# A change to a kernel

A Trainium2 kernel in Tile. Each change is traced through the code before it is run; then its result is given, and at the end why.

## The inputs

From the reference program:

~~~python
D_MODEL = 1024
BATCH = 1
SEQ = 2048
DEPTH = 2
DEC_BATCH = 1
DEC_SEQ = 32
PAST_LEN = 4096
CHUNK = 64
N_A_LAYERS = DEPTH // 2
N_B_LAYERS = DEPTH - N_A_LAYERS
A_HEADS = 8
A_DK = 128
A_DV = 128
A_QK = A_HEADS * A_DK
A_VW = A_HEADS * A_DV
CONV_W = 4
CONV_DIM = 2 * A_QK + A_VW
A_IN = CONV_DIM + A_VW + 2 * A_HEADS
B_Q_HEADS = 16
B_KV_HEADS = 4
B_GROUP = B_Q_HEADS // B_KV_HEADS
B_HD = 64
B_QW = B_Q_HEADS * B_HD
B_KVW = B_KV_HEADS * B_HD
B_IN = 2 * B_QW
WINDOW = 128
WINDOW_CHUNKS = WINDOW // CHUNK
ROPE_DIMS = B_HD // 4
ROPE_THETA = 500000.0
DN_ALPHA = (2 * DEPTH) ** 0.25
DN_BETA = (8 * DEPTH) ** -0.25
LN_EPS = 1e-5
RMS_EPS = 1e-6
kernel_name = 'yoco_gdn_swa_sink_stream_step'
_drawn_inputs = setup_inputs
def setup_inputs(seed: int = 0) -> dict:
    key = jax.random.key(seed)
    ks = jax.random.split(key, 24)
    def nrm(k, shape, scale):
        return jax.random.normal(k, shape, jnp.float32) * scale
    cache_rows = min(WINDOW, PAST_LEN)
    dt = jnp.exp(jax.random.uniform(ks[9], (N_A_LAYERS, A_HEADS), jnp.float32,
                                    minval=math.log(1e-3), maxval=math.log(1e-1)))
    return {
        'x_prompt': nrm(ks[0], (BATCH, SEQ, D_MODEL), 1.0),
        'x_sample': nrm(ks[1], (DEC_BATCH, DEC_SEQ, D_MODEL), 1.0),
        'state_delta': nrm(ks[2], (N_A_LAYERS, DEC_BATCH, A_HEADS, A_DK, A_DV), A_DK ** -0.5),
        'state_conv': nrm(ks[3], (N_A_LAYERS, DEC_BATCH, CONV_W - 1, CONV_DIM), 1.0),
        'cache_k': nrm(ks[4], (DEC_BATCH, cache_rows, B_KV_HEADS, B_HD), 1.0),
        'cache_v': nrm(ks[5], (DEC_BATCH, cache_rows, B_KV_HEADS, B_HD), 1.0),
        'a_w_in': nrm(ks[6], (N_A_LAYERS, D_MODEL, A_IN), D_MODEL ** -0.5),
        'a_conv_w': nrm(ks[7], (N_A_LAYERS, CONV_W, CONV_DIM), CONV_W ** -0.5),
        'a_log': jnp.log(jax.random.uniform(ks[8], (N_A_LAYERS, A_HEADS), jnp.float32, minval=1.0, maxval=16.0)),
        'a_dt_bias': dt + jnp.log(-jnp.expm1(-dt)),
        'a_norm_w': 1.0 + nrm(ks[10], (N_A_LAYERS, A_DV), 0.02),
        'a_w_out': nrm(ks[11], (N_A_LAYERS, A_VW, D_MODEL), (A_VW ** -0.5) * DN_BETA),
        'a_ln_g': 1.0 + nrm(ks[12], (N_A_LAYERS, D_MODEL), 0.02),
        'a_ln_b': nrm(ks[13], (N_A_LAYERS, D_MODEL), 0.02),
        'b_w_kv': nrm(ks[14], (D_MODEL, 2 * B_KVW), D_MODEL ** -0.5),
        'b_w_in': nrm(ks[15], (N_B_LAYERS, D_MODEL, B_IN), D_MODEL ** -0.5),
        'b_sinks': nrm(ks[16], (N_B_LAYERS, B_Q_HEADS), 0.5),
        'b_w_out': nrm(ks[17], (N_B_LAYERS, B_QW, D_MODEL), (B_QW ** -0.5) * DN_BETA),
        'b_ln_g': 1.0 + nrm(ks[18], (N_B_LAYERS, D_MODEL), 0.02),
        'b_ln_b': nrm(ks[19], (N_B_LAYERS, D_MODEL), 0.02),
    }
def setup_inputs(seed=0):
    import zlib
    import numpy as np
    out = dict(_drawn_inputs(seed))
    spreads = {}
    factors = {'a_norm_w': 8.0,
     'a_ln_g': 2.879,
     'a_ln_b': 2.677,
     'b_sinks': 64.0,
     'b_ln_g': 8.416,
     'b_ln_b': 8.252}
    for name, (base, spread) in spreads.items():
        noise = np.random.default_rng([zlib.crc32(name.encode()), seed]).standard_normal(out[name].shape)
        drawn = base * np.exp(spread * noise) if base else spread * noise
        out[name] = __import__('jax').numpy.asarray(drawn.astype(out[name].dtype))
    for name, factor in factors.items():
        out[name] = (out[name] * factor).astype(out[name].dtype)
    return out
~~~

## The kernel

This version passes the check below. Parts that the changes do not touch are left out, as marked.

~~~python
import itertools
import math
from contextlib import ExitStack
import numpy as np
import concourse.bass as bass
import concourse.tile as tile
from concourse import mybir
F32 = mybir.dt.float32
F32R = mybir.dt.float32r
I32 = mybir.dt.int32
AF = mybir.ActivationFunctionType
ALU = mybir.AluOpType
# ... lines 13 to 16 left out
NP = 2048
NS = 32
NT = NP + NS
TB = 416
NB = NT // TB
KC = D // 128
H = 8
# ... lines 24 to 27 left out
NTT = 17
def new_pool(tc, es, name, bufs=1, space=None, side=None):
# ... lines 30 to 35 left out
def fetch_weights(nc, pool, src, queue=None):
    raw = pool.tile([128, KC, 128], F32, tag="w_raw", name="w_raw", bufs=1)
    (queue or nc.sync).dma_start(raw[:], src)
    return raw
def split_fetched(nc, pool, raw, sub):
    hi = pool.tile([128, KC, 128], F32R, tag="w_hi", name="w_hi")
    lo = pool.tile([128, KC, 128], F32R, tag="w_lo", name="w_lo")
    nc.scalar.copy(hi[:], raw[:])
    sub.tensor_tensor(out=lo[:], in0=raw[:], in1=hi[:], op=ALU.subtract)
    return hi, lo
def split_weights(nc, pool, src, sub):
    return split_fetched(nc, pool, fetch_weights(nc, pool, src), sub)
def split_acts(nc, res, b, raws, sub):
    h = res.tile([128, KC, TB], F32R, tag=f"act_hi{b}", name=f"act_hi{b}")
    l = res.tile([128, KC, TB], F32R, tag=f"act_lo{b}", name=f"act_lo{b}")
    for s, raw in raws:
        nc.scalar.copy(h[:, s, :], raw)
        sub.tensor_tensor(out=l[:, s, :], in0=raw, in1=h[:, s, :], op=ALU.subtract)
    return h, l
def project(nc, ps, w, x):
    (hi, lo), (xh, xl) = w, x
    for k in range(KC):
        nc.tensor.matmul(ps, hi[:, k, :], xh[:, k, :], start=(k == 0), stop=False)
        nc.tensor.matmul(ps, hi[:, k, :], xl[:, k, :], start=False, stop=False)
        nc.tensor.matmul(ps, lo[:, k, :], xh[:, k, :], start=False, stop=(k == KC - 1))
        if k % 2 == 1:
            yield 1.13
UNITS = [("v", 0), ("k", 0)] + [(c, j) for j in range(4) for c in "qz"]
SLOTS = ("P1", "P2", "P3", "P4", "P5", "P6", "P7", "P8")
SOURCES = {"v": "w_v", "k": "w_k", "q": "b_w_q", "z": "b_w_z"}
def presplit(nc, pool, I, T):
    V = nc.vector
    def put(src, dst):
        hl = pool.tile([128, 2, 256], F32R, tag="pre_hl", name="pre_hl", bufs=4)
        nc.scalar.copy(hl[:, 0], src)
        V.tensor_tensor(out=hl[:, 1], in0=src, in1=hl[:, 0], op=ALU.subtract)
        nc.sync.dma_start(dst, hl[:].bitcast(F32))
    def outer(i, name, k):
        raw = pool.tile([128, 4, 256], F32, tag="pre_raw", name="pre_raw")
        nc.sync.dma_start(raw[:], I[name][k].rearrange("p (s c) -> p s c", s=4))
        for q in range(4):
            put(raw[:, q], T["wo"][i, k, :, :, q * 256:q * 256 + 256])
            yield
    def unit(n, m):
        kind, j = UNITS[n]
        raw = pool.tile([128, 2, 2, 256], F32, tag="pre_raw", name="pre_raw")
        for c in range(2):
            w = I[SOURCES[kind]][2 * j + c].rearrange("p (h m k) c -> p h m (k c)", h=2, m=2)
            nc.sync.dma_start(raw[:, c], w[:, :, m, :])
        a11, a12, a21, a22 = (raw[:, c, h] for c in range(2) for h in range(2))
        s1, s2 = (pool.tile([128, 256], F32, tag="pre_" + t, name=t) for t in ("s1", "s2"))
        def sum(out, a, b, op):
            V.tensor_tensor(out=out, in0=a, in1=b, op=op)
        def to(slot, src):
            put(src, T["w2"][n, SLOTS.index(slot), :, :, m * 256:m * 256 + 256])
        sum(s1[:], a21, a22, ALU.add)
        to("P1", a11)
        yield
        to("P2", a12)
        yield
        to("P8", a21)
        yield
        to("P4", a22)
        yield
        sum(a21, a11, a21, ALU.subtract)
        to("P5", s1[:])
        yield
        sum(s2[:], s1[:], a11, ALU.subtract)
        to("P7", a21)
        yield
        sum(a12, a12, s2[:], ALU.subtract)
        to("P6", s2[:])
        yield
        to("P3", a12)
        yield
    for k in range(KC):
        yield from outer(0, "a_w_out", k)
    for n in range(len(UNITS)):
        for m in range(2):
            yield from unit(n, m)
    for k in range(KC):
        yield from outer(1, "b_w_out", k)
def block_parts(b):
    lo, hi = b * TB, (b + 1) * TB
    if hi <= NP:
        return [(0, TB, lo)]
    return [(0, NP - lo, lo), (NP - lo, TB, NP)]
def drain(gen):
    for _ in gen:
# ... lines 125 to 131 stand in the diff
        self.ppl = new_pool(tc, left, "p1_psl", 2, PSUM, side="left")
        self.resr = new_pool(tc, right, "p1_resr", 1, side="right")
        self.big = new_pool(tc, mid, "p1_big", 2, side="right")
        self.one = one = new_pool(tc, mid, "p1_one", 1, side="right")
        self.ppr = new_pool(tc, right, "p1_psr", 4, PSUM, side="right")
        self.pt = new_pool(tc, mid, "p1_pt", 2, PSUM, side="right")
        self.turn = 0
        self.convw = one.tile([128, 24, 4], F32, tag="convw", name="convw")
        self.convs = one.tile([128, 24, 3], F32, tag="convs", name="convs")
        self.convo = one.tile([128, 24, 6], F32, tag="convo", name="convo")
        self.sel = one.tile([128, 4, 128], F32, tag="sel", name="sel")
        self.nwh = self.resl.tile([128, 1], F32, tag="nwh", name="nwh")
        raw = one.tile([128, KC, 16], F32, tag="th", name="wab_raw")
        wab = one.tile([128, KC, 32], F32, tag="parts", name="wab")
        nc.scalar.dma_start(raw[:], I["w_ab"])
        nc.gpsimd.memset(wab[:, :, 16:32], 0.0)
        nc.vector.tensor_copy(wab[:, :, 0:16], raw[:])
        self.fold = one.tile([128, 16], F32, tag="fold", name="fold")
# ... lines 150 to 180 stand in the diff
    def qkv(self):
        nc, I, T, G, big, one = self.nc, self.I, self.T, self.G, self.big, self.one
        G["triu"] = one.tile([128, 128], F32, tag="triu", name="triu")
        nc.sync.dma_start(G["triu"][:], I["triu"])
        G["ones"] = one.tile([128, 128], F32, tag="ones", name="ones")
        nc.gpsimd.memset(G["ones"][:], 1.0)
        gtmp = one.tile([128, 8, NTT, H], F32, tag="gtmp", name="gtmp")
# ... lines 188 to 206 stand in the diff
        for i in range(24):
            kind, h = i // 8, i % 8
            if i < 2:
                R = Rs[i]
            else:
                w = split_weights(nc, self.wp, I["w_in"][i], nc.gpsimd)
                R = self.row(i)
                if i == 23:
                    gate = self.split_gate(nc.gpsimd)
                    first = next(gate)
                for b in range(NB):
                    self.block(R, w, b)
                if i == 23:
                    next(gate)
                    self.gate = itertools.chain([first, None], gate)
            due += 224 / 20 if i >= 4 else 0
            while due >= 1 or i == 23:
                due -= 1
                if next(early, self) is self:
                    break
            nc.gpsimd.tensor_copy(self.convo[:, i, 0:3], R[:, NP:NP + 3])
            nc.gpsimd.tensor_copy(self.convo[:, i, 3:6], R[:, NT + 3:NT + 6])
            y = ys[i] if i < 2 else big.tile([128, NT + 3], F32, tag="y", name="y")
            self.conv(y, R, i, 3 * TB if i < 2 else 0, NT + 3)
            th = one.tile([128, NT + 3], F32, tag="th", name="th")
            nc.scalar.activation(th[:], y[:], AF.Tanh, scale=0.5)
            nc.vector.scalar_tensor_tensor(out=y[:], in0=th[:], scalar=1.0, in1=y[:], op0=ALU.add, op1=ALU.mult)
            dst = T["qkv"[kind]]
            nc.sync.dma_start(dst[0:NTT - 1, :, h, :].rearrange("t p k -> p t k"),
                              y[:, 0:NP].rearrange("p (t k) -> p t k", k=128))
            nc.scalar.dma_start(dst[NTT - 1, :, h, 0:NS], y[:, NP + 3:NP + 3 + NS])
            if kind == 2:
                continue
            nc.scalar.activation(th[:, 0:NP], y[:, 0:NP], AF.Square)
            nc.scalar.activation(th[:, NP:NT], y[:, NP + 3:NP + 3 + NS], AF.Square)
            nc.vector.transpose(R[:, 0:NT], th[:, 0:NT])
            nc.vector.tensor_reduce(out=parts[:, h, :], in_=R[:, 0:NT].rearrange("p (c j) -> p c j", j=32),
                                    axis=AX.X, op=ALU.add)
            if h == 7:
                norms(nc, G, parts, self.sel, kind, one, self.pt)
        nc.sync.dma_start(self.O["conv"][:, :, :], self.convo[:])
    def conv(self, y, R, i, a, z):
        self.nc.scalar.activation(y[:, a:z], R[:, a:z], AF.Copy, scale=self.convw[:, i, 0:1])
        for j in range(1, 4):
            self.nc.vector.scalar_tensor_tensor(out=y[:, a:z], in0=R[:, a + j:z + j], scalar=self.convw[:, i, j:j + 1],
                                                in1=y[:, a:z], op0=ALU.mult, op1=ALU.add)
    def row(self, i):
        R = self.big.tile([128, NT + 6], F32, tag="R", name="R")
        self.nc.gpsimd.memset(R[:, 0:3], 0.0)
# ... lines 256 to 263 stand in the diff
    def z(self, blocks, heads, pool, tags, ps, weights, lag=False):
        nc = self.nc
        late = None
        for h in heads:
            w = next(weights)
            for b in blocks:
                p = ps()
                yield from project(nc, p[:, :TB], w, self.x[b])
                th = pool.tile([128, TB], F32, tag=tags[0], name="zth")
                z = pool.tile([128, TB], F32, tag=tags[1], name="z")
                nc.scalar.activation(th[:], p[:, :TB], AF.Tanh, scale=0.5)
                if late:
                    nc.scalar.dma_start(*late)
                nc.vector.tensor_scalar(out=z[:], in0=p[:, :TB], scalar1=self.nwh[:, 0:1], scalar2=None, op0=ALU.mult)
                nc.vector.scalar_tensor_tensor(out=z[:], in0=th[:], scalar=1.0, in1=z[:], op0=ALU.add, op1=ALU.mult)
                store = self.T["z"][h, :, b * TB:(b + 1) * TB], z[:]
                if lag:
                    late = store
                else:
                    nc.sync.dma_start(*store)
                if b == blocks[0]:
                    next(weights)
        if late:
            nc.scalar.dma_start(*late)
    def split_gate(self, sub):
        def fetch(h):
            return fetch_weights(self.nc, self.wp, self.I["w_in"][24 + h])
        w = split_fetched(self.nc, self.wp, fetch(0), sub)
        raw = fetch(1)
        for h in range(8):
            yield w
            if h < 7:
                for t, d in zip(w, self.T["wz"][h]):
                    self.nc.sync.dma_start(d, t[:].rearrange("p k c -> p (k c)").bitcast(F32))
                w = split_fetched(self.nc, self.wp, raw, sub)
                raw = fetch(h + 2) if h < 6 else None
            else:
                self.last, self.next = w, self.kept(0)
            yield
    def kept(self, h):
        w = [self.wp.tile([128, KC, 128], F32R, tag=t, name=t) for t in ("w_hi", "w_lo")]
        for t, d, q in zip(w, self.T["wz"][h], (self.nc.sync, self.nc.scalar)):
            q.dma_start(t[:].rearrange("p k c -> p (k c)").bitcast(F32), d)
        return w
    def kept_gate(self):
        yield
        yield self.last
        yield
        w = self.next
        for h in range(7):
            ahead = self.kept(h + 1) if h < 6 else None
            yield w
            yield
            w = ahead
    def left_ps(self):
        return self.ppl.tile([128, 512], F32, tag="ps", name="ps")
def gates(nc, I, T, G, abT, gtmp, one, pt):
    V = nc.vector
    def bcast(ap):
        return ap.unsqueeze(1).to_broadcast([128, NTT, H])
    al = one.tile([128, H], F32, tag="g_al", name="g_al")
    nc.scalar.dma_start(al[:], I["a_log"].partition_broadcast(128))
    dtb = one.tile([128, H], F32, tag="g_dt", name="g_dt")
    nc.scalar.dma_start(dtb[:], I["dt_bias"].partition_broadcast(128))
    nc.scalar.activation(al[:], al[:], AF.Exp)
    x, e, s, r, w, gc = (gtmp[:, i] for i in range(2, 8))
    V.tensor_tensor(out=x, in0=abT[:, :, 0:8], in1=bcast(dtb), op=ALU.add)
    V.scalar_tensor_tensor(out=e, in0=x, scalar=-1.0, in1=x, op0=ALU.mult, op1=ALU.min)
    nc.scalar.activation(e, e, AF.Exp)
    V.tensor_scalar(out=s, in0=e, scalar1=2.0, scalar2=None, op0=ALU.add)
    V.reciprocal(out=s, in_=s)
    V.tensor_tensor(out=s, in0=s, in1=e, op=ALU.mult)
    V.tensor_tensor(out=w, in0=s, in1=s, op=ALU.mult)
    V.tensor_scalar(out=r, in0=w, scalar1=1.0 / 15.0, scalar2=None, op0=ALU.mult)
    for c in (13, 11, 9, 7, 5, 3):
        V.scalar_tensor_tensor(out=r, in0=r, scalar=1.0 / c, in1=w, op0=ALU.add, op1=ALU.mult)
    V.tensor_scalar(out=r, in0=r, scalar1=1.0, scalar2=2.0, op0=ALU.add, op1=ALU.mult)
    V.tensor_tensor(out=r, in0=r, in1=s, op=ALU.mult)
    V.scalar_tensor_tensor(out=r, in0=x, scalar=0.0, in1=r, op0=ALU.max, op1=ALU.add)
    V.scalar_tensor_tensor(out=r, in0=r, scalar=-1.0, in1=bcast(al), op0=ALU.mult, op1=ALU.mult)
    nc.gpsimd.memset(G["ekd"][:, NTT - 1, :], 0.0)
    nc.scalar.activation(w, abT[:, :, 8:16], AF.Exp, scale=-1.0)
    V.tensor_scalar(out=w, in0=w, scalar1=1.0, scalar2=None, op0=ALU.add)
    V.reciprocal(out=G["cc"], in_=w)
    ps = pt.tile([128, 512], F32, tag="tp", name="g_ps")
    n0 = (NTT - 1) * H
# ... lines 350 to 354 left out
    nc.gpsimd.memset(gc[:, NTT - 1, :], 0.0)
# ... lines 356 to 362 left out
    nc.scalar.activation(G["ekd"][:, 0:NTT - 1, :], gl[:, 0:NTT - 1, :], AF.Exp)
    nc.scalar.activation(G["ekd"][:32, NTT - 1, :], gl[:32, NTT - 1, :], AF.Exp)
    V.tensor_scalar(out=G["ngc"][:], in0=gc, scalar1=-1.0, scalar2=None, op0=ALU.mult)
    for t in range(NTT):
        n = min(128, NT - t * 128)
        tp = pt.tile([128, 512], F32, tag="tp", name="tp")
        nc.tensor.transpose(tp[:H, :n], gc[:n, t, :], G["ident"][:n, :n])
        row = one.tile([H, 128], F32, tag="g_row", name="g_row", bufs=2)
        V.tensor_copy(row[:, :n], tp[:H, :n])
        nc.scalar.dma_start(T["gcum"][t, :, :n], row[:, :n])
# ... lines 373 to 392 left out
def norms(nc, G, parts, sel, kind, one, pt):
    V = nc.vector
    ps = pt.tile([128, 512], F32, tag="tp", name="n_ps")
    pv = ps[:, 0:H * NTT].rearrange("p (h t) -> p h t", h=H)
    for c in range(4):
        m = NTT if c == 0 else NTT - 1
        nc.tensor.matmul(pv[:, :, 0:m], sel[:, c, :], parts[:, :, c::4], start=(c == 0), stop=(c == 3))
    w = H * NTT
# ... lines 401 to 413 left out
def rsqrt_power(nc, G, pool, x, n, w, tag, small=0.0):
# ... lines 415 to 423 left out
class Delta:
    SPLIT = 25
    def __init__(self, tc, es, I, O, T, G):
        self.nc, self.I, self.O, self.T, self.G = tc.nc, I, O, T, G
        nc = tc.nc
        R = "right"
        self.one = one = new_pool(tc, es, "d_one", 1, side=R)
        self.two = new_pool(tc, es, "d_two", 2, side=R)
        self.four = new_pool(tc, es, "d_four", 4, side=R)
        self.sml = new_pool(tc, es, "d_sml", 1, side=R)
        self.keep = self.two
        self.pa = new_pool(tc, es, "d_pa", 2, PSUM, side=R)
        self.pb = new_pool(tc, es, "d_pb", 1, PSUM, side=R)
        self.pc = new_pool(tc, es, "d_pc", 2, PSUM, side=R)
        self.pd = new_pool(tc, es, "d_pd", 1, PSUM, side=R)
# ... lines 439 to 459 left out
    def load(self, ch, name, halves=(0, 1)):
        nc, T, n = self.nc, self.T, ch.n
        ts = slice(ch.t0, ch.t0 + n)
        pool, tag, bufs = (self.sml, "vz", 5) if name in "vz" else (self.four, name, 5 if name == "q" else 4)
        tiles = ch.__dict__.setdefault(name, [])
        for q in halves:
            hs = slice(q * 4, q * 4 + 4)
# ... lines 467 to 472 left out
            tiles.append(t)
    def decays(self, ch):
        nc, V, G = self.nc, self.nc.vector, self.G
        n, ti = ch.n, ch.ti
        ch.E = []
        for q in range(2):
# ... lines 479 to 481 left out
            ch.E.append(E)
# ... lines 483 to 488 left out
    def lower(self, ch):
# ... lines 490 to 493 left out
        for q in range(2):
            hs = slice(q * 4, q * 4 + 4)
# ... lines 496 to 500 left out
        for b in range(n // 32):
            bs = slice(32 * b, 32 * b + 32)
            nc.scalar.copy(nb[bs], ch.npr[bs, :, bs])
        ch.L = self.two.tile([128, 32, 32], F32, tag="L", name="L")
        ch.Tt = self.keep.tile([128, 32, 8], F32, tag="Tt", name="Tt")
        nc.scalar.copy(ch.Tt[:n], self.tinit[:n])
# ... lines 507 to 523 left out
    def turn_k(self, ch):
        nc, G, n = self.nc, self.G, ch.n
        ch.kd = []
        for q in range(2):
# ... lines 528 to 534 left out
            ch.kd.append(kd)
            yield
    def turn_v(self, ch):
        nc, G, n = self.nc, self.G, ch.n
        ch.vn = []
        for q in range(2):
# ... lines 541 to 546 left out
            ch.vn.append(vn)
            yield
    def inside(self, ch):
        nc, V, n = self.nc, self.nc.vector, ch.n
        ch.at = []
        for q in range(2):
            kt, qt, E = ch.k[q], ch.q[q], ch.E[q]
            at = self.four.tile([128, 4, 128], F32, tag="at", name="at")
# ... lines 555 to 558 left out
            ch.at.append(at)
# ... lines 560 to 580 left out
    def invert(self, ch):
# ... lines 582 to 585 left out
        pairs = [(slice(r, r + 32), slice(r + 32, r + 64)) for r in (0, 64)]
# ... lines 587 to 594 left out
        for b in (0, 1):
            bs = slice(32 * b, 32 * b + 32)
            nc.scalar.copy(ta[bs, :, bs], tcf[bs])
# ... lines 598 to 604 left out
        nc.scalar.copy(ta[t0, :, s0], up[t0, :, 0:32])
# ... lines 606 to 612 left out
        low, high = slice(0, 64), slice(64, 128)
# ... lines 614 to 616 left out
        nc.scalar.copy(ta[high, 0:4], y2p[high, 0:4])
        nc.scalar.copy(self.yb[:], y2p[low, 4:8])
        for b in (2, 3, 0, 1):
            bs = slice(32 * b, 32 * b + 32)
            nc.scalar.copy(u[bs, :, bs], ucp[bs])
# ... lines 622 to 637 left out
    def changes(self, ch):
        nc, n = self.nc, ch.n
        ch.vs = []
        for q in range(2):
# ... lines 642 to 645 left out
            nc.scalar.copy(vs[:n], vp[:n])
            ch.vs.append(vs)
            yield
    def seen(self, ch):
# ... lines 650 to 652 left out
        for q in range(2):
            op = self.pd.tile([128, 4, 128], F32, tag="op", name="op")
            for j in range(4):
                nc.tensor.matmul(op[:n, j, :], ch.q[q][:, j, :n], self.S[q][:, j, :], start=(j == 0), stop=False,
                                 skip_group_check=True)
            yield
            for j in range(4):
                nc.tensor.matmul(op[:n, j, :], ch.at[q][:n, j, :n], ch.vs[q][:n, j, :], start=False, stop=(j == 3),
                                 skip_group_check=True)
            o = self.two.tile([128, 4, 128], F32, tag="o", name="o")
            ch.o.append(o)
            nc.scalar.copy(o[:n], op[:n])
            yield
    def advance(self, ch):
        nc, V, G, n = self.nc, self.nc.vector, self.G, ch.n
        sps = []
        for q in range(2):
# ... lines 670 to 672 left out
            sps.append(sp)
# ... lines 674 to 702 left out
        nc, V, T, n = self.nc, self.nc.vector, self.T, ch.n
# ... lines 704 to 711 left out
    def run(self, chunks, S, first, second, side, done):
        V, P = self.nc.vector, self.nc.gpsimd
        none = iter(())
        at = lambda i: chunks[i] if 0 <= i < len(chunks) else None
# ... lines 716 to 754 left out
        for i in range(len(chunks) + 1):
# ... lines 756 to 827 left out
            if i in (11, 12):
                second.step()
# ... lines 830 to 841 left out
    def save(self, name):
        for q in range(2):
            self.nc.sync.dma_start(self.O[name][q * 4:q * 4 + 4].rearrange("h p v -> p h v"), self.S[q][:])
    def sampled(self, pool):
        S = []
        for q in range(2):
            t = pool.tile([128, 4, 128], F32, tag=f"Sp{q}", name="Sp", bufs=1)
            self.nc.sync.dma_start(t[:], self.I["state_delta"][q * 4:q * 4 + 4].rearrange("h p v -> p h v"))
            S.append(t)
        return S
class Ahead(Delta):
    def __init__(self, tc, es, left, I, O, T, G):
        self.nc, self.I, self.O, self.T, self.G = tc.nc, I, O, T, G
# ... lines 855 to 860 left out
    def inverses(self, chunks):
# ... lines 862 to 867 left out
        for i, (ch, tmp) in enumerate(zip(chunks, tmps)):
# ... lines 869 to 894 left out
class OutNorm:
    def __init__(self, tc, es, name, side, I, pre, banks, wo, G):
        self.nc = nc = tc.nc
        self.G = G
# ... lines 899 to 912 left out
    def split(self, got, n):
        nc = self.nc
        g, r = got
        ghi = self.two.tile([128, KC, 128], F32R, tag="g_hi", name="g_hi")
        glo = self.two.tile([128, KC, 128], F32R, tag="g_lo", name="g_lo")
        nc.scalar.copy(ghi[:, :, :n], g[:, :, :n])
        nc.vector.tensor_tensor(out=glo[:, :, :n], in0=g[:, :, :n], in1=ghi[:, :, :n], op=ALU.subtract)
        return ghi, glo, r
    def tile(self, got, n, tail=False):
        nc, V = self.nc, self.nc.vector
        ghi, glo, r = got
        st = self.two.tile([128, 2, 6], F32, tag="st", name="st")
        w = self.w
        for c in range(2):
            cs = slice(c * 512, c * 512 + 512)
            ps = self.pp.tile([128, 512], F32, tag="po", name="po")
            for k in range(KC):
                nc.tensor.matmul(ps[:n], ghi[:, k, :n], w[0][k][:, cs], start=(k == 0), stop=False)
                nc.tensor.matmul(ps[:n], ghi[:, k, :n], w[1][k][:, cs], start=False, stop=False)
                nc.tensor.matmul(ps[:n], glo[:, k, :n], w[0][k][:, cs], start=False, stop=(k == KC - 1))
                if k % 2 == 1:
                    yield 6 * 0.227
            V.scalar_tensor_tensor(out=r[:n, cs], in0=r[:n, cs], scalar=ALPHA, in1=ps[:n], op0=ALU.mult, op1=ALU.add)
            V.bn_stats(out=st[:n, c, :], in_=r[:n, cs])
        mv = self.two.tile([128, 2], F32, tag="mv", name="mv")
        V.bn_aggr(out=mv[:n], in_=st[:n])
        rs = rsqrt_power(nc, self.G, self.two, mv[:n, 1:2], n, 1, "ln", LN_EPS)
        tabs = self.tabs
        if not tail:
            nb = self.two.tile([128, 1], F32, tag="nb", name="nb")
            V.scalar_tensor_tensor(out=nb[:n], in0=mv[:n, 0:1], scalar=-1.0, in1=rs[:n], op0=ALU.mult, op1=ALU.mult)
            nc.scalar.activation(r[:n], r[:n], AF.Identity, bias=nb[:n, 0:1], scale=rs[:n, 0:1])
            nc.gpsimd.tensor_tensor(out=r[:n], in0=r[:n], in1=tabs[0][:n], op=ALU.mult)
            nc.gpsimd.tensor_tensor(out=r[:n], in0=r[:n], in1=tabs[1][:n], op=ALU.add)
        else:
            for c in range(2):
                cs = slice(c * 512, c * 512 + 512)
                V.scalar_tensor_tensor(out=r[:n, cs], in0=r[:n, cs], scalar=mv[:n, 0:1], in1=tabs[0][:n, cs],
                                       op0=ALU.subtract, op1=ALU.mult)
                V.scalar_tensor_tensor(out=r[:n, cs], in0=r[:n, cs], scalar=rs[:n, 0:1], in1=tabs[1][:n, cs],
                                       op0=ALU.mult, op1=ALU.add)
        yield r
class O1:
    def __init__(self, tc, es, I, O, T, G):
        self.nc, self.I, self.T, self.G = tc.nc, I, T, G
        self.on = OutNorm(tc, es, "o1", "left", I, "a", 2, T["wo"][0], G)
        self.steps = 0
        self.bank = None
    def fetch(self, c0, row, n):
        return self.on.fetch(self.T["g"][c0 // 128, :, :, :n], self.I["x"][row:row + n, :], n)
    def turned(self, h, c0, row, n):
        nc, T = self.nc, self.T
        room = None if self.bank is not None else self.on.one.tile([128, KC, 128], F32, tag="g", name="hT")
        for q in range(2):
# ... lines 967 to 972 left out
            (nc.scalar.copy if q == 0 else nc.vector.tensor_copy)(hT[:, :, :n], tr[:, :, :n])
            nc.sync.dma_start(T["hT"][q * 4:q * 4 + 4, :, c0:c0 + n].rearrange("h p t -> p h t"), hT[:, :, :n])
            yield 0.44
    def tiles(self, tiles, ready, more):
        late = extra = iter(())
        got = self.fetch(*tiles[0])
        yield 0.0
        got = self.on.split(got, tiles[0][2])
        yield 0.0
        for i, t in enumerate(tiles):
# ... lines 983 to 987 left out
            for j, out in enumerate(self.on.tile(got, t[2], True)):
# ... lines 989 to 997 left out
            got = ahead
# ... lines 999 to 1002 left out
class P2:
# ... lines 1004 to 1007 left out
    def __init__(self, tc, ring, right, mid, I, O, T, G):
        self.tc, self.nc, self.I, self.O, self.T, self.G = tc, tc.nc, I, O, T, G
        self.wp = new_pool(tc, ring, "p2_w", self.RING, side="right")
# ... lines 1011 to 1029 left out
        self.todo, self.second, self.staged = [], [], []
    def load_right(self):
        nc = self.nc
        self.x0 = [[self.res.tile([128, TB], F32R, tag=f"x{s}{k}", name=f"x0_{s}") for k in range(KC)] for s in "hl"]
        raws = []
        def fetch(k):
            raw = self.wk.tile([128, TB], F32, tag=("ra", "rs")[k % 2], name="act_raw", bufs=4 - k % 2)
            nc.sync.dma_start(raw[:], self.T["hT"][k, :, 0:TB])
            raws.append(raw)
# ... lines 1039 to 1041 left out
        for k in range(KC):
            yield
            nc.scalar.copy(self.x0[0][k][:], raws[k][:])
            nc.gpsimd.tensor_tensor(out=self.x0[1][k][:], in0=raws[k][:], in1=self.x0[0][k][:], op=ALU.subtract)
# ... lines 1046 to 1050 left out
    def queries(self, n):
        if n not in self.ahead:
            nc, T = self.nc, self.T
            if n == "s":
                qs = self.kp.tile([128, 8, NS], F32, tag="qs", name="qs", bufs=2)
                nc.sync.dma_start(qs[:], T["bq"][:, :, NP:NT].rearrange("h p t -> p h t"))
# ... lines 1057 to 1068 left out
    def open_left(self, left):
        self.resl = new_pool(self.tc, left, "p2_resl", 1, side="left")
        self.ppl = new_pool(self.tc, left, "p2_psl", 6, PSUM, side="left")
    def high(self, name, k, src):
        h, l = (self.resl.tile([128, TB], F32R, tag=f"{name}{s}{k}", name="xs_" + s) for s in "hl")
        self.nc.scalar.copy(h[:], src[:])
# ... lines 1075 to 1078 left out
    def fetch(self, ph, k):
        t0 = (2 * ph - 1) * TB
        raw = {}
        for h, b in ((0, 0), (0, 1), (1, 1), (1, 0)):
            raw[h, b] = t = self.stg.tile([128, TB], F32, tag=f"s{h}{b}", name=f"b{h + 1}{b + 1}")
            self.nc.sync.dma_start(t[:], self.T["hT"][4 * h + k, :, t0 + b * TB:t0 + b * TB + TB])
        self.staged.append(raw)
    def load_pair(self, ph):
# ... lines 1087 to 1089 left out
        self.cs = [self.resl.tile([128, 2 * TB], F32, tag=c, name=c) for c in ("cos", "sin")]
# ... lines 1091 to 1124 left out
    def load(self, most=2):
        for _ in range(most):
            if self.loads and len(self.held) < self.RING:
                what, slot = self.loads.pop(0)
                w = self.wp.tile([128, 2, 4, 128], F32R, tag="w", name="w")
                if what is None:
                    flat = w[:].rearrange("p s k c -> p (s k c)")
                    self.nc.sync.dma_start(flat.bitcast(F32), self.T["wo"][1][slot // 2, :, slot % 2])
                    self.out.append(flat)
# ... lines 1134 to 1136 left out
                self.held.append((what, slot, w))
# ... lines 1138 to 1142 left out
        return self.ppr.tile([128, 512], F32, tag="ps", name="ps")
    def spare(self):
        return self.wk.tile([128, 4, 128], F32, tag="rs", name="hT")
    def product(self, ps, w, x, first, last, ks=range(4)):
        nc = self.nc
        for k in ks:
            xh, xl = x[k]
            nc.tensor.matmul(ps, w[:, 0, k], xh[:], start=first and k == 0, stop=False, skip_group_check=True)
            nc.tensor.matmul(ps, w[:, 0, k], xl[:], start=False, stop=False, skip_group_check=True)
            nc.tensor.matmul(ps, w[:, 1, k], xh[:], start=False, stop=last and k == 3, skip_group_check=True)
    def units(self, units):
        self.loads = [(u, s) for u in units for s in self.slots(u)] + [(None, i) for i in range(self.RING)]
        self.held, self.out = [], []
# ... lines 1156 to 1159 left out
    def after(self, most=2):
        second, self.second = self.second, []
        for f in second:
            then = f()
            if then is not None:
                self.second.append(then)
        for _ in range(most):
            if self.todo:
                then = self.todo.pop(0)()
                if then is not None:
                    self.second.append(then)
    def rest(self):
        while self.todo or self.second:
# ... lines 1173 to 1180 left out
        ps = (self.ppl or self.ppr).tile([128, 512], F32, tag="ps", name="ps")[:, :TB]
# ... lines 1182 to 1197 left out
    def winograd(self, unit):
# ... lines 1199 to 1202 left out
        A, B, C = (self.ppl.tile([128, 512], F32, tag="ps", name="ps")[:, :TB] for _ in range(3))
        def new(tag):
            pool, bufs = (self.wk, 4) if tag == "ra" else (self.resl, 1)
# ... lines 1206 to 1250 left out
    def post(self, kind, i, a, t0, cs, off):
        nc, V, O, T = self.nc, self.nc.vector, self.O, self.T
        ts = slice(t0, t0 + TB)
# ... lines 1254 to 1260 left out
        def turn():
# ... lines 1262 to 1268 left out
            nc.scalar.copy(vt, tr[:, 0:3, :])
            nc.scalar.copy(vb[:TB - 384, 0:128], tr[:TB - 384, 3, :])
            cs = slice(i * 128, i * 128 + 128)
# ... lines 1272 to 1280 left out
        def add(s):
            V.tensor_tensor(out=a[:], in0=a[:], in1=s[:], op=ALU.add)
            nc.sync.dma_start(T["bk" if kind == "k" else "bq"][i, :, ts], a[:])
            if kind == "k" and t0 + TB == NT:
                nc.scalar.dma_start(O["k_last"][i, :, :], a[:, TB - 160:TB])
                nc.scalar.dma_start(O["s_kT"][i, :, 96:128], a[:, TB - NS:TB])
        def wait():
            return turn if t0 else lambda: lambda: turn()
        self.todo.append({"z": gate, "v": wait}.get(kind, rope))
class Attention:
    def __init__(self, tc, left, keep, I, O, T, G):
        self.keep = keep
        self.tc, self.nc, self.I, self.O, self.T, self.G = tc, tc.nc, I, O, T, G
# ... lines 1294 to 1306 left out
        self.pend, self.todo, self.prev = [], [], None
        self.data, self.probs, self.turned = {}, {}, {}
        self.late = False
    def open_right(self, right, pieces):
        nc, tc = self.nc, self.tc
        R = "right"
        self.oone = new_pool(tc, right, "u_one", 1, side=R)
        self.otwo = new_pool(tc, right, "u_two", 2, side=R)
        self.pp = new_pool(tc, right, "u_pp", 1, PSUM, side=R)
        self.ps_t.append(new_pool(tc, right, "u_pt", 1, PSUM, side=R))
# ... lines 1317 to 1326 left out
    def load_v(self, a, z):
        nc, T = self.nc, self.T
        both = T["bv"][a * 64:z * 64, :].rearrange("(c k) d -> k c d", k=128)
        nc.sync.dma_start(self.vp[:, a // 2:z // 2, :], both)
        for h in range(2):
            rows, off = slice(h * 64, h * 64 + 64), slice(64 - h * 64, 128 - h * 64)
# ... lines 1333 to 1341 left out
    def start(self, n):
        nc, T, two = self.nc, self.T, self.two
# ... lines 1344 to 1347 left out
        if n == "s":
            qs = self.qs(n)
            nc.sync.dma_start(zs[:, :, :NS], T["bz"][:, :, NP:NT].rearrange("h p t -> p h t"))
# ... lines 1351 to 1353 left out
            nc.sync.dma_start(self.ks[:, :, 128:160], T["bk"][:, :, NP:NT].rearrange("a p t -> p a t"))
# ... lines 1355 to 1357 left out
            nc.sync.dma_start(self.vn[:], T["bv"][NP:NT, :])
# ... lines 1359 to 1370 left out
        at = 0 if pair is None else (pair * 2 - c0) * 64
        return c0 * 64, nk, pair, at, one, 0 if one is None else (one - c0) * 64
    def scores(self, n):
        nc = self.nc
        qs = self.start(n)[0]
        tiles = []
        for p in range(2):
            S = self.scores_tile()
            if n == "s":
                for half in range(2):
                    hs = slice(half * 64, half * 64 + 64)
                    nc.tensor.matmul(S[:, half, 0, :160], qs[hs, p * 4:p * 4 + 4, :], self.ks[hs, p, :],
                                     start=True, stop=True)
                tiles.append((S[:, :, 0, :160], self.sks[:, p * 2:p * 2 + 2]))
            else:
# ... lines 1386 to 1389 left out
                for u in range(2):
                    for half in range(2):
                        hs = slice(half * 64, half * 64 + 64)
                        nc.tensor.matmul(S[:, half, u, :nk], qs[hs, n % 2, p * 4 + 2 * u:p * 4 + 2 * u + 2, :],
                                         kT[hs, p, k0:k0 + nk], start=True, stop=True)
                tiles.append((S[:, :, :, :nk].rearrange("r h u k -> r (h u) k"), self.nsk[:, p * 4:p * 4 + 4]))
        for p, t in enumerate(tiles):
# ... lines 1397 to 1406 left out
    def exps(self, n, p):
# ... lines 1408 to 1410 left out
        P = thr.tile([128, 4, 192], F32, tag="P", name="P")
# ... lines 1412 to 1417 left out
    def norm(self, n, p):
# ... lines 1419 to 1422 left out
        def scale(out, part, f):
            nc.gpsimd.tensor_tensor(out=out, in0=part, in1=f, op=ALU.mult)
# ... lines 1425 to 1427 left out
        else:
            _, _, pair, at, single, off = self.keys(n)
            if pair is not None:
                part = P[:, :, at:at + 128]
                scale(part, part, sm[:].unsqueeze(2).to_broadcast([128, 4, 128]))
# ... lines 1433 to 1438 left out
    def turn(self, n, p):
        nc, V, thr, ident = self.nc, self.nc.vector, self.thr, self.G["ident"]
        P, single = self.probs.pop((n, p))
        pt = thr.tile([128, 6, 128], F32, tag="pt", name="pt")
        self.turned[n, p] = pt
        if n == "s":
            for half in range(2):
# ... lines 1446 to 1448 left out
                nc.scalar.copy(pt[:, 2 * half, :], tr[:, 0, :])
                V.tensor_copy(pt[:32, 2 * half + 1, :], tr[:32, 1, :])
                yield
            return
        _, _, pair, at, one, _ = self.keys(n)
# ... lines 1454 to 1458 left out
        for copy in (nc.scalar.copy, V.tensor_copy):
            now, src = src[:3], src[3:]
            if now:
                tr = self.turn_tile()
                for i, (_, a) in enumerate(now):
                    nc.tensor.transpose(tr[:, i, :], a, ident[:, :])
                c = now[0][0]
                copy(pt[:, c:c + len(now), :], tr[:, :len(now), :])
            yield
    def values(self, n):
# ... lines 1469 to 1472 left out
        for p in range(2):
            pt = self.turned.pop((n, p))
            if n == "s":
                for half in range(2):
                    gs = slice((p * 2 + half) * 64, (p * 2 + half) * 64 + 64)
                    oo = ot[half * 64:half * 64 + 64, p, 0:128]
                    nc.tensor.matmul(oo, self.vc[:, gs], pt[:, 2 * half, :], start=True, stop=False)
                    nc.tensor.matmul(oo, self.vn[:, gs], pt[:32, 2 * half + 1, :], start=False, stop=True)
                of = ot[:, p, 0:128].rearrange("p (t k) -> p t k", t=4)
                sl = slice(0, NS)
            else:
                _, _, pair, _, one, _ = self.keys(n)
                if pair is not None:
                    for h in range(2):
                        hs = slice(h * 64, h * 64 + 64)
                        nc.tensor.matmul(ot[hs, p], self.vp[:, pair, p * 128 + h * 64:p * 128 + h * 64 + 64],
                                         pt[:, 2 * h:2 * h + 2, :], start=True, stop=one is None)
                if one is not None:
                    for h in range(2):
                        hs = slice(h * 64, h * 64 + 64)
                        nc.tensor.matmul(ot[hs, p], self.vd[:, one, p, hs], pt[:, 4:6, :],
                                         start=pair is None, stop=True)
                of = ot[:, p].rearrange("q (t k) -> q t k", t=4)
                sl = slice((n % 2) * 64, (n % 2) * 64 + 64)
            gated.append((p, of))
        for p, of in gated:
            V.tensor_tensor(out=graw[:, p * 4:p * 4 + 4, sl], in0=of, in1=zs[:, p * 4:p * 4 + 4, sl], op=ALU.mult)
        if n == "s":
            self.pend.append((NP, NS, graw))
        elif n % 2 == 1:
            self.pend.append(((n - 1) * 64, 128, graw))
# ... lines 1504 to 1576 left out
    def rest(self):
# ... lines 1578 to 1580 left out
        for f in self.todo:
            f()
    def ready(self):
# ... lines 1584 to 1588 left out
        nc.scalar.copy(ghi[:, :, :n], graw[:, :, :n])
# ... lines 1590 to 1592 left out
    def outs(self, got):
        while got is not None:
            ahead = None
            last = self.late and not self.pend
            for j in self.finish(*got, last):
                if j == 2:
                    for f in self.todo:
                        f()
                    self.todo = []
# ... lines 1602 to 1604 left out
            got = ahead
    def finish(self, t0, n, r, ghi, glo, tail):
# ... lines 1607 to 1610 left out
        for c in range(2):
            cs = slice(c * 512, c * 512 + 512)
# ... lines 1613 to 1629 left out
        def scale():
# ... lines 1631 to 1635 left out
            nc.sync.dma_start(self.O["y"][t0:t0 + n, :], r[:n])
        if not tail:
            self.todo.append(scale)
        else:
            halves = [slice(c * 512, c * 512 + 512) for c in range(2)]
# ... lines 1641 to 1643 left out
            for cs, queue in zip(halves, (nc.sync, nc.scalar)):
                V.scalar_tensor_tensor(out=r[:n, cs], in0=r[:n, cs], scalar=rs[:n, 0:1], in1=tabs[1][:n, cs],
                                       op0=ALU.mult, op1=ALU.add)
                queue.dma_start(self.O["y"][t0:t0 + n, cs], r[:n, cs])
        yield 7
class Filler:
# ... lines 1650 to 1658 left out
    def step(self):
# ... lines 1660 to 1662 left out
def program(tc, I, O, T, G):
    nc = tc.nc
    left, right, mid = ExitStack(), ExitStack(), ExitStack()
    p1 = P1(tc, left, right, mid, I, O, T, G)
# ... lines 1667 to 1671 left out
    ahead = Ahead(tc, mid, left, I, O, T, G).inverses(chunks[:2])
    ET = mybir.EngineType
    with tc.manual_schedule(engines={ET.PE, ET.DVE, ET.Activation}):
# ... lines 1675 to 1681 left out
    delta = Delta(tc, right, I, O, T, G)
# ... lines 1683 to 1685 left out
    def gated():
        yield from p1.z((3, 4), (7, *range(7)), zp, ("zth", "z"), p1.left_ps, kept)
        left.close()
        o1.append(O1(tc, left, I, O, T, G))
# ... lines 1690 to 1695 left out
    def both(a, b):
        for i, _ in enumerate(a):
            drain(itertools.islice(b, 2 if i < 4 else 1))
        drain(b)
    def outputs():
        tiles = [(t * 128, t * 128, min(128, NT - t * 128)) for t in range(NTT)]
        yield from o1[0].tiles(tiles, lambda t: t[0] in sent, more)
    def more(i):
        if i == 0:
            yield from p2[0].load_right()
            fill.append(p2[0].units(sequence))
# ... lines 1707 to 1722 left out
    with tc.manual_schedule(engines={ET.PE, ET.DVE, ET.Activation}):
# ... lines 1724 to 1726 left out
    p2.append(P2(tc, ring, right, mid, I, O, T, G))
    o1[0].room = p2[0].spare
    o1[0].bank = p2[0].right_ps
    with tc.manual_schedule(engines={ET.PE, ET.DVE, ET.Activation}):
# ... lines 1731 to 1735 left out
    with tc.manual_schedule(engines={ET.PE, ET.DVE, ET.Activation, ET.Pool}):
# ... lines 1737 to 1749 left out
    att = Attention(tc, left, p2.keep, I, O, T, G)
    order = list(range(10, 32)) + ["s"] + list(range(10))
    with tc.manual_schedule(engines={ET.PE, ET.DVE, ET.Activation, ET.SP}):
# ... lines 1753 to 1756 left out
        for i, _ in enumerate(att.opening([order.pop(0) for _ in range(4)], p2.after)):
# ... lines 1758 to 1770 left out
    with tc.manual_schedule(engines={ET.PE, ET.DVE, ET.Activation}):
# ... lines 1772 to 1779 left out
def make_consts(tc, I, pool):
    nc = tc.nc
    G = {}
# ... lines 1783 to 1786 left out
    for name in ("hn", "eq", "ekd", "egl", "ngc"):
        G[name] = pool.tile([128, NTT, H], F32, tag=name, name="t_" + name)
    return G
OUT_SHAPES = {
    "conv": (128, 24, 6),
# ... lines 1792 to 1797 left out
    "y": (NT, D),
}
def host_inputs(inp):
# ... lines 1801 to 1805 left out
    out["xT"] = c(x.reshape(NB, TB, KC, 128).transpose(0, 3, 2, 1))
    w = inp["a_w_in"][0]
    out["w_in"] = c(w[:, :4096].reshape(KC, 128, 32, 128).transpose(2, 1, 0, 3))
# ... lines 1809 to 1838 left out
    cs = np.ones((128, NT), f)
    sn = np.zeros((128, NT), f)
# ... lines 1841 to 1851 left out
SCRATCH = {
    "q": (NTT, 128, 8, 128),
    "k": (NTT, 128, 8, 128),
    "v": (NTT, 128, 8, 128),
    "z": (8, 128, NT),
    "gcum": (NTT, 8, 128),
    "o": (NS, 8, 128),
    "g": (NTT, 128, 8, 128),
    "h": (NT, D),
    "hT": (8, 128, NT),
    "bq": (8, 128, NT),
    "bz": (8, 128, NT),
    "bk": (2, 128, NT),
    "bv": (NT, 256),
}
SPLIT_SCRATCH = {"wz": (8, 2, 128, D), "w2": (10, 8, 128, 2, 512), "wo": (2, KC, 128, 2, D)}
def kernel(**inputs):
# ... lines 1869 to 1872 left out
    arrays, I, O = {}, {}, {}
    for k, a in host.items():
        arrays[f"in_{k}"] = a
        I[k] = nc.dram_tensor(f"in_{k}", a.shape, F32, kind="ExternalInput").ap()
    for k, shape in OUT_SHAPES.items():
        O[k] = nc.dram_tensor(f"out_{k}", shape, F32, kind="ExternalOutput").ap()
    with tile.TileContext(nc, schedule_with_timeline_sim=True) as tc, ExitStack() as es:
        cons = new_pool(tc, es, "cons", side="left")
        dr = new_pool(tc, es, "scratch", 1, DRAM)
        T = {k: dr.tile(list(shape), F32, tag=k, name="s_" + k) for k, shape in SCRATCH.items()}
        T.update({k: dr.tile(list(shape), F32, tag=k, name="s_" + k) for k, shape in SPLIT_SCRATCH.items()})
        G = make_consts(tc, I, cons)
        program(tc, I, O, T, G)
        nc.sync.dma_start(O["s_kT"][:, :, 0:96], I["cache_kT"][:, :, 32:128])
        nc.scalar.dma_start(O["s_v"][0:96, :], I["cache_v"][32:128, :])
        nc.scalar.dma_start(O["s_v"][96:128, :], T["bv"][NP:NT, :])
        nc.sync.dma_start(O["v_last"][:, :], T["bv"][NP - 128:NP, :])
    r = run_bass_kernel_spmd(nc, [arrays], core_ids=[0]).results[0]
    o = {k: np.asarray(r[f"out_{k}"]) for k in OUT_SHAPES}
    conv = o["conv"].transpose(2, 1, 0).reshape(2, 3, 3072)
    kl = o["k_last"][:, :, 0:128].transpose(2, 0, 1).reshape(1, 128, 4, 64)
    sk = o["s_kT"].transpose(2, 0, 1).reshape(1, 128, 4, 64)
    outs = (
# ... lines 1896 to 1898 left out
        conv[0][None, None],
# ... lines 1900 to 1902 left out
        conv[1][None, None],
# ... lines 1904 to 1907 left out
~~~

## The check

Each version is built for the chip and then run in the instruction-level simulator with its race detector on. The run must end, and the outputs must be finite and agree with the reference within bounds. A version can fail by a data race, a semaphore race, a deadlock, NaN or inf, wrong values, a read of memory that it has not written, or a refusal by the build. The simulator fills memory that was never written with NaN and refuses most reads of bytes that still belong to an earlier tile. Tile gives a tile its slot at its first write; tiles of one tag take their slots in the order in which the code first writes them, while other ready work may be reordered; a deadlock over slots is found when the kernel is built. The race detector takes semaphore waits and drains, with what follows from them, as order. Queue order serves between TensorE's matmuls and transposes, except in the row-tile case below; on another engine it does not order a compute instruction's write after an earlier compute instruction's read, whatever the distance. It also counts as data races, when nothing orders them, two engines on one PSUM bank and 32-partition quadrant, reads included; two matmuls from different row tiles of one tiling mode into one bank and quadrant; and two Pool instructions in which different Q7 cores both read or both write the same 16 partitions, the cores being counted from each operand's start partition. A wait on an engine's compute instruction covers its earlier compute instructions. Most reads of SBUF or PSUM bytes last written under another tensor's name are refused, padding included.

## Change 1, to the kernel above

~~~diff
--- before.py
+++ after.py
@@ -125,7 +125,7 @@
         pass
 class P1:
     def __init__(self, tc, left, right, mid, I, O, T, G):
-        self.nc, self.I, self.O, self.T, self.G = tc.nc, I, O, T, G
+        self.tc, self.nc, self.I, self.O, self.T, self.G = tc, tc.nc, I, O, T, G
         nc = tc.nc
         self.resl = new_pool(tc, left, "p1_resl", 1, side="left")
         self.wp = new_pool(tc, left, "p1_w", 2, side="left")
@@ -150,31 +150,36 @@
         nc.vector.tensor_copy(self.fold[:], G["ident"][:, 0:16])
         for j in range(1, 4):
             nc.vector.tensor_tensor(out=self.fold[:], in0=self.fold[:], in1=G["ident"][:, 32 * j:32 * j + 16], op=ALU.add)
+        self.wab = wab
         self.abr = one.tile([128, NT], F32, tag="th", name="abr")
         self.x, self.w0 = [], []
-        for b in range(NB):
-            if b < 2:
-                self.w0.append(split_weights(nc, self.wp, I["w_in"][b], nc.gpsimd))
-            raws = []
-            ps = self.ps()
-            step = 2 if b == 0 else 4
-            for q in range(KC // step):
-                raw = self.big.tile([128, step, TB], F32, tag="Ry"[q % 2], name="act_raw")
-                s = slice(q * step, q * step + step)
-                (nc.sync if q % 2 == 0 else nc.scalar).dma_start(raw[:], I["xT"][b][:, s, :])
-                raws.append((s, raw[:]))
-                for i in range(step):
-                    k = q * step + i
-                    j = k % 4
-                    nc.tensor.matmul(ps[32 * j:32 * j + 32, :TB], wab[:, k, :], raw[:, i, :], start=(k < 4),
-                                     stop=(k >= KC - 4), skip_group_check=True)
-            nc.scalar.copy(self.abr[:, b * TB:(b + 1) * TB], ps[:, :TB])
-            self.x.append(split_acts(nc, self.resr if b < 3 else self.resl, b, raws, nc.vector))
+        self.part(0)
         nc.sync.dma_start(self.convw[:], I["conv_w"])
         nc.sync.dma_start(self.convs[:], I["conv_state"])
         nc.sync.dma_start(self.nwh[:], I["norm_w"])
         nc.scalar.mul(self.nwh[:], self.nwh[:], 0.5)
         nc.scalar.dma_start(self.sel[:], I["sel"])
+    def part(self, b):
+        nc, I = self.nc, self.I
+        if b == 0:
+            self.w0.append(split_weights(nc, self.wp, I["w_in"][0], nc.gpsimd))
+        raws = []
+        ps = self.pt.tile([128, 512], F32, tag="tp", name="tp")
+        step = 2 if b == 0 else 4
+        for q in range(KC // step):
+            raw = self.big.tile([128, step, TB], F32, tag="Ry"[q % 2], name="act_raw")
+            s = slice(q * step, q * step + step)
+            (nc.sync if q % 2 == 0 else nc.scalar).dma_start(raw[:], I["xT"][b][:, s, :])
+            raws.append((s, raw[:]))
+            for i in range(step):
+                k = q * step + i
+                j = k % 4
+                nc.tensor.matmul(ps[32 * j:32 * j + 32, :TB], self.wab[:, k, :], raw[:, i, :], start=(k < 4),
+                                 stop=(k >= KC - 4), skip_group_check=True)
+        nc.scalar.copy(self.abr[:, b * TB:(b + 1) * TB], ps[:, :TB])
+        self.x.append(split_acts(nc, self.resr if b < 3 else self.resl, b, raws, nc.vector))
+        if b == 0:
+            self.w0.append(split_weights(nc, self.wp, I["w_in"][1], nc.gpsimd))
     def ps(self):
         self.turn += 1
         return (self.ppl if self.turn % 3 == 0 else self.ppr).tile([128, 512], F32, tag="ps", name="ps")
@@ -188,19 +193,27 @@
         G["cc"] = gtmp[:, 3]
         abT = gtmp[:, 0:2].rearrange("p a t h -> p (a t h)").rearrange("p (t c) -> p t c", c=16)
         nc.gpsimd.memset(abT[:, NTT - 1, :], 0.0)
-        Rs = [self.row(0), self.row(1)]
-        for b in range(NB):
-            for t in range(b * TB // 128, NTT if b == NB - 1 else (b + 1) * TB // 128):
+        with self.tc.manual_schedule(engines={mybir.EngineType.PE}):
+            got = {}
+            for b, todo in enumerate((((0, 0), (1, 0)), ((0, 1), (1, 1)), ((0, 2),), ((1, 2),), ())):
+                if b:
+                    self.part(b)
+                for i, c in todo:
+                    got[i, c] = self.products(self.w0[i], c)
+            Rs = [self.row(0), self.row(1)]
+            for (i, c), ps in got.items():
+                self.copies(Rs[i], ps, c)
+            ys = [big.tile([128, NT + 3], F32, tag="y", name="y") for i in range(2)]
+            for i in range(2):
+                self.conv(ys[i], Rs[i], i, 0, 3 * TB)
+            self.block(Rs[0], self.w0[0], 3)
+            for t in range(NTT):
                 n = min(128, NT - t * 128)
                 tp = self.pt.tile([128, 512], F32, tag="tp", name="tp")
                 nc.tensor.matmul(tp[:n, :16], self.abr[:, t * 128:t * 128 + n], self.fold[:], start=True, stop=True)
                 nc.vector.tensor_copy(abT[:n, t, :], tp[:n, :16])
-            for i in range(2):
+            for i, b in ((1, 3), (0, 4), (1, 4)):
                 self.block(Rs[i], self.w0[i], b)
-            if b == 2:
-                ys = [big.tile([128, NT + 3], F32, tag="y", name="y") for i in range(2)]
-                for i in range(2):
-                    self.conv(ys[i], Rs[i], i, 0, 3 * TB)
         gates(nc, I, T, G, abT, gtmp, one, self.pt)
         parts = one.tile([128, 8, NT // 32], F32, tag="parts", name="parts")
         early, due = presplit(nc, one, I, T), 0.0
@@ -256,8 +269,12 @@
         self.nc.gpsimd.tensor_copy(R[:, NP + 3:NP + 6], self.convs[:, i, :])
         return R
     def block(self, R, w, b):
+        self.copies(R, self.products(w, b), b)
+    def products(self, w, b):
         ps = self.ps()
         drain(project(self.nc, ps[:, :TB], w, self.x[b]))
+        return ps
+    def copies(self, R, ps, b):
         for (a, z, tok) in block_parts(b):
             off = tok + 3 if tok < NP else tok + 6
             self.nc.scalar.copy(R[:, off:off + z - a], ps[:, a:z])
~~~

### Trace

1. The hunks, in order.
 - `P1.__init__` also stores `self.tc`.
 - The loop over `NB` leaves `__init__`. `self.wab` is kept and `self.part(0)` runs. The new `part(b)` takes its accumulator from `self.pt` tag "tp" instead of `self.ps()`, and both `w0` entries are made in `part(0)`.
 - `qkv` gains a PE `manual_schedule`, holding parts 1 to 4, six products kept in `got`, the later `Rs`, the copies, the two convs, block (0,3), 17 fold matmuls, then blocks (1,3), (0,4), (1,4).
 - `block` is divided into `products` and `copies`.
 Tags touched: R, y, th, parts, tp, ps, w_raw, w_hi, w_lo, act_hi/lo.

2. Are all names set when `part(0)` runs? `self.wp`, `self.resl`, `self.resr`, `self.big`, `self.pt`, `self.turn`, `self.wab`, `self.abr`, `self.x` and `self.w0` are all assigned above the call. `self.I` and `self.tc` are set in the first statement. `mybir` is imported. No attribute of P1 shadows `part`, `products` or `copies`. This closes.

3. PSUM count: do six live products fit? `part` no longer calls `self.ps()`, so `self.turn` is 0 before the first product. Turns and pools are: (0,0) turn 1 ppr, (1,0) turn 2 ppr, (0,1) turn 3 ppl, (1,1) turn 4 ppr, (0,2) turn 5 ppr, (1,2) turn 6 ppl. That is four in ppr with 4 buffers and two in ppl with 2 buffers, so no product waits for a slot. A seventh before the copies would have needed the slot of turn 1. `self.block(Rs[0], self.w0[0], 3)` is turn 7, ppr, and stands after every `self.copies`. Its slot is freed by the ACT copy of (0,0), which does not depend on turn 7. The banks total 2 + 4 + 2 = 8.

4. Can the copies wait on PE work placed later? A copy needs `Rs[i]`, whose first write is the gpsimd memset of `R[:, 0:3]`. Tag R has two slots. Part 0 takes q0 and q2 (R) and q1 and q3 (y). Parts 1 to 4 each take one R and one y, because step 4 gives two trips. `Rs[0]` follows the R tile of part 3 and `Rs[1]` that of part 4. Those release after their four matmuls, the ACT `hi` copy and the DVE subtract. All the matmuls stand before turn 7 in the fixed PE order, and part 4 comes before `Rs` in the code. The cycle would need `Rs` first-written before a raw tile of tag R; the code writes the raws first. No cycle.

5. Does `part` deadlock on tag "tp"? Parts 0 to 4 use slots 0,1,0,1,0. Part 2 waits for the ACT copy of part 0 into `abr`, which waits only on part 0's matmuls. The fold tiles then take the same two slots in turn: t=0 waits for part 3's copy, t=1 for part 4's, t=2 for the DVE copy of t=0, and t=16 for that of t=14. Each reader depends only on earlier PE work.

6. Is `x[c]` present for each product? At b=0 the products use `x[0]`, from `part(0)`. At b=1 part 1 appends `x[1]`, then (0,1) and (1,1). At b=2 `x[2]`, then (0,2). At b=3 `x[3]` is appended and (1,2) uses `x[2]`. At b=4 `x[4]` is appended with no product. Blocks (0,3), (1,3), (0,4), (1,4) come later. The indices hold. Turn 3's product reads `w0[0]` and `x[1]`, and nothing here overwrites either: the act tags carry b in their name.

7. Weights: `w0[0]` and `w0[1]` fill the two buffers of w_hi and w_lo. `w_raw` has one, so the second fetch waits for the first split, which waits on no product. At i=2 `split_weights` takes the slot of `w0[0]`, whose last reader is block (0,4), placed earlier. Good.

8. Who writes `abr` before the fold reads? Tag "th", one buffer: `wab_raw` is read by `tensor_copy` before `abr` gets its first write in part 0. Parts 0 to 4 write columns 0–416, …, 1664–2080. All are written before t=0, so t=3, columns 384–512, spans blocks 0 and 1 safely. t=16 reads 2048–2080. The next "th" tile comes in the loop over 24, after the folds. `wab`, tag "parts", is now read by parts 1 to 4 in `qkv`; the next "parts" tile is allocated after `gates`, later in the code. No foreign bytes are read.

9. The accumulator in a "tp" bank: matmuls write `ps[32 * j:32 * j + 32, :TB]` with K=128, so there is one row tile and four column tiles. k=0..3 start quadrants 0..3, and k=4..7 accumulate into them. By the Trainium skill's PSUM page, a start clears bits only in the quadrants written, so the four groups do not disturb each other. 416 columns are 1664 bytes, inside one 2 KiB bank, and ACT reads exactly those columns on partitions all four quadrants wrote. All these operands are legal for TensorE and ScalarE.

10. Do the early convs read unwritten R? `self.conv(ys[i], Rs[i], i, 0, 3 * TB)` reads columns up to 1248+3 = 1251. Memset gives 0–3, and blocks 0, 1, 2 give 3–419, 419–835, 835–1251. Complete. Later, block 3 gives 1251–1667 and block 4 gives 1667–2051 and 2054–2086, with `convs` filling 2051–2054. The second conv, from 1248, comes after these. `ys` take tag y after part 3 and 4's y raws, and are first written in order 0, 1. The same ys tiles are used at i<2 in the loop.

11. Does the fixed PE order drop a cross-engine wait? `manual_schedule` names only PE and the waits come from tile accesses, so each ACT read of a product or of "tp" still gets its wait. ACT and DVE reach different banks unless in one tile or in tiles that take one slot in turn, as on "tp", where the later tile waits for the earlier one's copy (step 5), and within a "tp" tile there is one reader only. After the region the turn count is 10 instead of 15, which shifts which pool serves i≥2. Each of those tiles is copied out at once by `block`, so no set of live tiles depends on the phase.

12. Space: SBUF tile shapes and tags are unchanged. A raw of 4·416·4 = 6656 bytes stays under R's 8344. The call site of `qkv` is in left-out lines and decides whether regions nest; nothing printed makes that a fault. The riskiest access is turn 7's reuse of a ppr bank with six products held, closed by the copies placed before it and by the exact 4 + 2 split. The forecast is that the change is a legal reordering and passes.

Verdict before the run: it passes the check (chance of passing: 88 in 100).

### Result

The version passed the check. It also gave the right result on a Trainium2 chip.

## Why change 1 passed

A near version deadlocked:

~~~text
DeadlockException: Deadlock detected!
Tile act_raw_246 (needed by I-247, InstDMACopy from kernel.py::172) is waiting for a slot of tag 'R' of pool 'p1_big' (bufs=2); all of that tag's slots are held by R_176, R_179.
Tile w_raw_901 (needed by I-902, InstDMACopy from kernel.py::38) is waiting for a slot of tag 'w_raw' (without tag= or offset=, a tile's tag is its name) of pool 'p1_w' (bufs=1); all of that tag's slots are held by w_raw_745.
Tile w_hi_747 (needed by I-749, InstTensorCopy from kernel.py::43) is waiting for a slot of tag 'w_hi' (without tag= or offset=, a tile's tag is its name) of pool 'p1_w' (bufs=2); all of that tag's slots are held by w_hi_127, w_hi_161.
[cut]
~~~

From that version to this one:

~~~diff
--- before.py
+++ after.py
@@ -165,5 +165,5 @@
             self.w0.append(split_weights(nc, self.wp, I["w_in"][0], nc.gpsimd))
         raws = []
-        ps = self.ps()
+        ps = self.pt.tile([128, 512], F32, tag="tp", name="tp")
         step = 2 if b == 0 else 4
         for q in range(KC // step):
@@ -194,20 +194,25 @@
         abT = gtmp[:, 0:2].rearrange("p a t h -> p (a t h)").rearrange("p (t c) -> p t c", c=16)
         nc.gpsimd.memset(abT[:, NTT - 1, :], 0.0)
-        Rs = [self.row(0), self.row(1)]
         with self.tc.manual_schedule(engines={mybir.EngineType.PE}):
-            for b in range(NB):
+            got = {}
+            for b, todo in enumerate((((0, 0), (1, 0)), ((0, 1), (1, 1)), ((0, 2),), ((1, 2),), ())):
                 if b:
                     self.part(b)
-                self.block(Rs[0], self.w0[0], b)
-                for t in range(b * TB // 128, NTT if b == NB - 1 else (b + 1) * TB // 128):
-                    n = min(128, NT - t * 128)
-                    tp = self.pt.tile([128, 512], F32, tag="tp", name="tp")
-                    nc.tensor.matmul(tp[:n, :16], self.abr[:, t * 128:t * 128 + n], self.fold[:], start=True, stop=True)
-                    nc.vector.tensor_copy(abT[:n, t, :], tp[:n, :16])
-                self.block(Rs[1], self.w0[1], b)
-                if b == 2:
-                    ys = [big.tile([128, NT + 3], F32, tag="y", name="y") for i in range(2)]
-                    for i in range(2):
-                        self.conv(ys[i], Rs[i], i, 0, 3 * TB)
+                for i, c in todo:
+                    got[i, c] = self.products(self.w0[i], c)
+            Rs = [self.row(0), self.row(1)]
+            for (i, c), ps in got.items():
+                self.copies(Rs[i], ps, c)
+            ys = [big.tile([128, NT + 3], F32, tag="y", name="y") for i in range(2)]
+            for i in range(2):
+                self.conv(ys[i], Rs[i], i, 0, 3 * TB)
+            self.block(Rs[0], self.w0[0], 3)
+            for t in range(NTT):
+                n = min(128, NT - t * 128)
+                tp = self.pt.tile([128, 512], F32, tag="tp", name="tp")
+                nc.tensor.matmul(tp[:n, :16], self.abr[:, t * 128:t * 128 + n], self.fold[:], start=True, stop=True)
+                nc.vector.tensor_copy(abT[:n, t, :], tp[:n, :16])
+            for i, b in ((1, 3), (0, 4), (1, 4)):
+                self.block(Rs[i], self.w0[i], b)
         gates(nc, I, T, G, abT, gtmp, one, self.pt)
         parts = one.tile([128, 8, NT // 32], F32, tag="parts", name="parts")
@@ -265,6 +270,10 @@
         return R
     def block(self, R, w, b):
+        self.copies(R, self.products(w, b), b)
+    def products(self, w, b):
         ps = self.ps()
         drain(project(self.nc, ps[:, :TB], w, self.x[b]))
+        return ps
+    def copies(self, R, ps, b):
         for (a, z, tok) in block_parts(b):
             off = tok + 3 if tok < NP else tok + 6
~~~

The change could most easily have broken at the two slots of tag "R". Each of parts 1 to 4 draws one activation tile from it (the other of its two trips takes tag "y"), and `Rs` needs both slots at least until all five blocks are copied in.

In the near version `Rs = [self.row(0), self.row(1)]` stood before parts 1 to 4, and `row` writes at once with a memset. The message shows the outcome: `act_raw_246` waits for tag 'R', held by `R_176` and `R_179`. These are the two rows: in P1 only `row` names a tile "R". They stay live until their later blocks arrive, and those blocks need the parts that cannot load. The waits for `w_raw` and `w_hi` likely follow, since `w_hi_127` and `w_hi_161` fit the two `w0` entries.

Here every part precedes `Rs`, so `Rs` takes slots that parts 3 and 4 release. The price is six products held in PSUM, four in `ppr` and two in `ppl`, exactly their buffers. `ps = self.pt.tile(...)` keeps the accumulators out of those pools. With `self.ps()`, part 3 would be turn 9 and want a third `ppl` bank while (1,0) and (1,1) wait for `Rs[1]` (not run).

The rule, slots given at first write and in code order within a tag, comes from the check's text and the message.

The trace in hindsight. Step 4 decided it: it named the near version's cycle, "`Rs` first-written before a raw tile of tag R", and closed it by the code order. Step 3 closed the other real risk, recounted: turns 1, 2, 4, 5 in `ppr`, turns 3 and 6 in `ppl`, turn 7 after the copies. Step 5's slots for "tp" and step 10's column ranges also recount correctly. Step 12 noted that the call site of `qkv` is left out; the pass settles that doubt for the build and simulator. The separate chip run gave the right result.

To carry over. When loads and long-lived tiles share a tag and a change interleaves them, check that every load the long-lived tiles depend on is first written before they take the slots, then count the PSUM banks held meanwhile against each pool's buffers.
